# A change to a kernel

A Trainium2 kernel in raw Bass. Each change is traced through the code before it is run; then its result is given, and at the end why.

## The inputs

From the reference program:

~~~python
D_MODEL = 1024
BATCH = 1
SEQ = 512
DEPTH = 1
DEC_BATCH = 8
DEC_SEQ = 8
PAST_LEN = 4096
PAGE_SIZE = 128
D_MIX = D_MODEL
D_POOL = D_MIX // 2
D_CONV = D_MIX - D_POOL
POOL_WINDOWS = (2, 4, 8, 16)
N_POOL_GROUPS = len(POOL_WINDOWS)
POOL_GROUP = D_POOL // N_POOL_GROUPS
POOL_STATE = max(POOL_WINDOWS) - 1
CONV_HEADS = 8
CONV_HEAD_DIM = D_CONV // CONV_HEADS
CONV_W = 3
D_IN = D_POOL + 3 * D_CONV
N_EXPERT_GROUPS = 4
EXPERTS_PER_GROUP = 8
N_EXPERTS = N_EXPERT_GROUPS * EXPERTS_PER_GROUP
TOP_K_IN_GROUP = 2
D_EXPERT = D_MODEL // 2
DEEPNORM_ALPHA = (2.0 * DEPTH) ** 0.25
DEEPNORM_BETA = (8.0 * DEPTH) ** -0.25
LN_EPS = 1e-5
kernel_name = "hymba_pool_shortconv_hiermoe_step"
_drawn_inputs = setup_inputs
def setup_inputs(seed: int = 0) -> dict:
    key = jax.random.key(seed)
    ks = jax.random.split(key, 20)
    f32 = jnp.float32
    nrm = lambda k, shape, s: jax.random.normal(k, shape, f32) * s
    return {
        "x_prompt": nrm(ks[0], (BATCH, SEQ, D_MODEL), 1.0),
        "x_sample": nrm(ks[1], (DEC_BATCH, DEC_SEQ, D_MODEL), 1.0),
        "state_pool": nrm(ks[2], (DEC_BATCH, POOL_STATE, D_POOL), 1.0),
        "state_conv": nrm(ks[3], (DEC_BATCH, CONV_W - 1, D_CONV), 1.0),
        "w_in": nrm(ks[4], (D_MODEL, D_IN), D_MODEL ** -0.5),
        "w_pool_map": nrm(ks[5], (N_POOL_GROUPS, POOL_GROUP, POOL_GROUP), POOL_GROUP ** -0.5),
        "pool_scale": 1.0 + nrm(ks[6], (D_POOL,), 0.02),
        "conv_w": nrm(ks[7], (CONV_W, D_CONV), CONV_W ** -0.5),
        "w_out": nrm(ks[8], (D_MIX, D_MODEL), D_MIX ** -0.5 * DEEPNORM_BETA),
        "ln1_g": 1.0 + nrm(ks[9], (D_MODEL,), 0.02),
        "ln1_b": nrm(ks[10], (D_MODEL,), 0.02),
        "w_group": nrm(ks[11], (D_MODEL, N_EXPERT_GROUPS), D_MODEL ** -0.5),
        "b_group": nrm(ks[12], (N_EXPERT_GROUPS,), 0.01),
        "w_expert": nrm(ks[13], (D_MODEL, N_EXPERTS), D_MODEL ** -0.5),
        "b_expert": nrm(ks[14], (N_EXPERTS,), 0.01),
        "w1": nrm(ks[15], (N_EXPERTS, D_MODEL, D_EXPERT), D_MODEL ** -0.5),
        "w3": nrm(ks[16], (N_EXPERTS, D_MODEL, D_EXPERT), D_MODEL ** -0.5),
        "w2": nrm(ks[17], (N_EXPERTS, D_EXPERT, D_MODEL), D_EXPERT ** -0.5 * DEEPNORM_BETA),
        "ln2_g": 1.0 + nrm(ks[18], (D_MODEL,), 0.02),
        "ln2_b": nrm(ks[19], (D_MODEL,), 0.02),
    }
def setup_inputs(seed=0):
    import zlib
    import numpy as np
    out = dict(_drawn_inputs(seed))
    spreads = {}
    factors = {'pool_scale': 11.355, 'b_group': 8.0, 'b_expert': 22.51, 'ln2_g': 8.368, 'ln2_b': 8.213}
    for name, (base, spread) in spreads.items():
        noise = np.random.default_rng([zlib.crc32(name.encode()), seed]).standard_normal(out[name].shape)
        drawn = base * np.exp(spread * noise) if base else spread * noise
        out[name] = __import__('jax').numpy.asarray(drawn.astype(out[name].dtype))
    for name, factor in factors.items():
        out[name] = (out[name] * factor).astype(out[name].dtype)
    return out
~~~

## The kernel

This version passes the check below. Parts that the changes do not touch are left out, as marked.

~~~python
from contextlib import ExitStack
import concourse.bass as bass
from concourse import mybir
F32 = mybir.dt.float32
F32R = mybir.dt.float32r
BF16 = mybir.dt.bfloat16
I32 = mybir.dt.int32
ALU = mybir.AluOpType
ACT = mybir.ActivationFunctionType
AX = mybir.AxisListType
P = 128
D = 1024
KD = D // P
SEQ = 512
NB, NS = 8, 8
T = SEQ + NB * NS
HALF = T // 2
NT = 5
ROWS = [P, P, P, P, NB * NS]
DP = 512
# ... lines 21 to 28 left out
EG, EPG = 4, 8
E = EG * EPG
NR = EG + E
F = 512
KF = F // P
SLOTS = 64
XTILES = (2 * T) // SLOTS
TILES = E + 1 + XTILES
NQ = (T - 1) // SLOTS
ALPHA = 2.0 ** 0.25
EPS = 1e-5
PAIR = 2 * SLOTS
PAIRS = E // 2
EARLY_BLOCKS = 9
YR, ZR = 4, 4
FAR = 8192.0
BLK = KD * F
FH = F // 2
DH = D // 2
# ... lines 48 to 60 stand in the diff
    loads = []
    for t in range(E + 1):
        loads += [(kind, t) for kind in ("w1", "w3")]
        loads += [("w2", s) for s in ([t - 1] if t < STAGGERED else [t - 1, t] if t == STAGGERED else [t]) if s >= 0]
# ... lines 65 to 70 stand in the diff
def place(kind, t):
    n = PLACE[kind, SHARED if t == SHARED + 1 else t]
    return HOME[n], LANDED[n]
MORE = [HOME[n] for n in (-3, -2, -1)]
MORE_LANDED = [16 * HOME.count(b) for b in MORE]
def build(nc, x_prompt, x_sample, state_pool, state_conv, w_in, w_pool_map, pool_scale, conv_w, w_out,
          ln1_g, ln1_b, w_group, b_group, w_expert, b_expert, w1, w3, w2, ln2_g, ln2_b,
          y_prompt, y_sample, pool_prompt, conv_prompt, pool_sample, conv_sample):
    ctx = ExitStack()
    with ctx:
        def sem(name):
            return ctx.enter_context(nc.semaphore(name))
# ... lines 83 to 87 left out
        def at(name, offset, *shape, dt=F32):
            return nc.alloc_sbuf_tensor_at(name, [P, *shape], dt, offset=offset)
# ... lines 90 to 101 left out
        wout_part = [[at("w_out_high0", BLOCKS_AT + 4 * 6 * BLK, KD, DP, dt=F32R),
                      at("w_out_low0", BLOCKS_AT + 4 * 7 * BLK, KD, DP, dt=F32R)],
                     [at("w_out_high1", BLOCKS_AT, KD, DP, dt=F32R),
                      at("w_out_low1", BLOCKS_AT + 4 * 8 * BLK, KD, DP, dt=F32R)]]
        mix_low = at("mix_low", MIX_AT, KD, T, dt=F32R)
        mix_part = [mix_high, mix_low]
        io_flat = at("io", MIX_AT, 6 * D)[:, :]
        hot_first = at("hot_first", HOT_AT, 2, NT, SLOTS)
        hot = at("hot", HOT_AT, NT, PAIR)
        silu = at("silu", HOT_AT + 4 * NT * PAIR, FH)[:, :]
        final_row = at("final_row", HOT_AT + 4 * NT * PAIR + 4 * FH, TILES, dt=I32)
        sample_row = at("sample_row", HOT_AT + 4 * NT * PAIR + 4 * FH + 224, TILES, dt=I32)
# ... lines 114 to 118 left out
        def sb(name, shape, dt=F32):
            offset, n = small[0], {F32: 4, I32: 4, BF16: 2}[dt]
# ... lines 121 to 123 left out
            return nc.alloc_sbuf_tensor_at(name, shape, dt, offset=offset)
        equal_at = small[0]
        equal = sb("equal", [P, 2 * NT, SLOTS])
# ... lines 127 to 132 stand in the diff
        hT = sb("hT", [P, 2, P])[:, :, :]
        ye_mem = sb("ye", [P, 2, DH])
        ident = sb("ident", [P, P])
        before_at = small[0]
        before = sb("before", [P, P], BF16)
        order = nc.alloc_sbuf_tensor_at("order", [1, E], I32, offset=before_at)
        ones = sb("ones", [P, P], BF16)
        iota = sb("iota", [P, SLOTS])
        slots = sb("slots", [P, SLOTS], BF16)
        rev = sb("rev", [P, EPG])
        edges = sb("edges", [P, NQ])
        tokval = sb("tokval", [P, NT])
# ... lines 145 to 154 left out
        first_row = sb("first_row", [P, TILES], I32)
        slot_gate = sb("slot_gate", [P, TILES])
        slot_first = sb("slot_first", [P, TILES])
        extra = sb("extra", [1, XTILES + 1], I32)
        def block_at(b):
            return blocks[:, b, :]
        def in_block(b):
            return block_at(b).rearrange("p (k f) -> p k f", k=KD)
        def out_block(b):
            return block_at(b).rearrange("p (k d) -> p k d", k=KF)
        ye = [ye_mem[:, u, :] for u in range(2)] + [ye_more[:, u, :] for u in range(2)]
        prev = [prev_mem[:, w, :] for w in range(ZR)]
# ... lines 167 to 172 stand in the diff
        area = blocks[:, 5:7, :].rearrange("p a b -> p (a b)")
        vext = [area[:, i * VEXT:(i + 1) * VEXT] for i in range(2)]
        wsum = [area[:, (2 + i) * VEXT:(3 + i) * VEXT] for i in range(2)]
        pooled = area[:, 4 * VEXT:4 * VEXT + T]
        mixT = io_flat[:, 0:2 * NG * T].rearrange("p (j t) -> p j t", j=2 * NG)
        x1T = io_flat[:, NT * D:NT * D + D].rearrange("p (k t) -> p k t", k=KD)
        here = 2 * NG * T
        vtail = io_flat[:, here:here + NG * VTAIL].rearrange("p (j t) -> p j t", j=NG)
        here += NG * VTAIL
        poolT = io_flat[:, here:here + NG * NB * HIST].rearrange("p (j t) -> p j t", j=NG)
        here += NG * NB * HIST
        convT = io_flat[:, here:here + NG * NB * CHIST].rearrange("p (j t) -> p j t", j=NG)
        here += NG * NB * CHIST
        utail = io_flat[:, here:here + NG * UTAIL].rearrange("p (j t) -> p j t", j=NG)
        equal_flat = equal[:, :, :].rearrange("p a c -> p (a c)")
        pool_rows = ln1[:, 0, 0:DP]
        conv_rows = ln1[:, 0, DP:2 * DP]
        chan_rows = ln1[:, 1, 0:DP]
        counts = equal_flat[:, 0:HIST]
        xe = ln1[:, 0, :].rearrange("p (g d) -> p g d", g=2)
        xe_of = [xe, xe_odd[:, :, :]]
        xeT = ln1[:, 1, :].rearrange("p (k s) -> p k s", k=KD)
# ... lines 195 to 223 left out
        pos, quot, base, expert, tile_no, col, later, near, last_one = [take(NT * 2) for _ in range(9)]
        crowded, by_place, moved = take(E), take(E), take(E)
        busiest, found, shift = take(1), take(1), take(1)
# ... lines 227 to 233 stand in the diff
        value_loaded = [sem(f"value_loaded{c}") for c in range(NG)]
        win_loaded = [sem(f"win_loaded{c}") for c in range(1, 4)]
        wout_loaded = [sem(f"wout_loaded{h}") for h in range(2)]
# ... lines 237 to 240 left out
        fills_made = sem("fills_made")
# ... lines 242 to 248 left out
        in_act, in_dve = sem("in_act"), sem("in_dve")
# ... lines 250 to 255 left out
        tail_stored = sem("tail_stored")
        out_done, out_kept = sem("out_done"), sem("out_kept")
        x1_ready, x1_stored = sem("x1_ready"), sem("x1_stored")
# ... lines 259 to 262 left out
        logits_done, logits_kept = sem("logits_done"), sem("logits_kept")
        diff_ready, exp_ready = sem("diff_ready"), sem("exp_ready")
        mask_ready = sem("mask_ready")
# ... lines 266 to 271 stand in the diff
        fetched, xe_kept = sem("fetched"), sem("xe_kept")
        xe_turned, xeT_ready = sem("xe_turned"), sem("xeT_ready")
        h1_done = sem("h1_done")
# ... lines 275 to 277 left out
        y_filled = sem("y_filled")
# ... lines 279 to 295 left out
        def wait(eng, semaphore, value):
            if not (isinstance(value, int) and value == 0):
                eng.wait_ge(semaphore, value)
# ... lines 299 to 304 left out
        def _(sp):
# ... lines 306 to 323 left out
            sp.dma_start(win_b, win[:, :, 2 * DP:3 * DP]).then_inc(win_loaded[0], 16)
            sp.dma_start(w_router[:, :, 0:EG], w_group.rearrange("(p k) c -> p k c", k=KD)).then_inc(router_loaded, 16)
            sp.dma_start(w_router[:, :, EG:NR], w_expert.rearrange("(p k) c -> p k c", k=KD)).then_inc(router_loaded, 16)
            sp.dma_start(b_router[:, 0:EG], b_group.partition_broadcast(P)).then_inc(router_loaded, 16)
            sp.dma_start(b_router[:, EG:NR], b_expert.partition_broadcast(P)).then_inc(router_loaded, 16)
            sp.wait_ge(rows_kept, 2)
            sp.dma_start(ln1[:, 0, :], ln1_g.partition_broadcast(P)).then_inc(ln1_loaded, 16)
# ... lines 331 to 337 stand in the diff
                    sp.dma_start(in_block(b), src.rearrange("(p c) f -> p c f", c=KD)).then_inc(block_loaded[b], 16)
            def load_out(b, e):
                src = w2[e] if isinstance(e, int) else w2[bass.DynSlice(e, 1)].rearrange("e f d -> (e f) d")
                sp.dma_start(out_block(b).rearrange("p (g c) d -> p g c d", g=2),
                             src.rearrange("(g p c) d -> p g c d", g=2, c=KF // 2)).then_inc(block_loaded[b], 16)
            def block_free(n):
                kind, t = LOADS[n - EARLY_BLOCKS]
                sp.wait_ge({"w1": h1_done, "w3": h_done, "w2": y_done}[kind], t + 2 if t == SHARED else t + 1)
            chosen = {}
            def expert_of(t):
                p = t if t <= SHARED else t - 1
                if p < EARLY:
# ... lines 350 to 353 left out
            def load(n):
                kind, t = LOADS[n]
                if kind == "w3" and t == E:
                    e = expert_of(t)
                    src = w3[bass.DynSlice(e, 1)].rearrange("e d f -> (e d) f").rearrange("(p c) f -> p c f", c=KD)
                    for g, landed in ((0, block_loaded[HOME[n]]), (1, last_in_loaded)):
                        sp.dma_start(in_block(HOME[n])[:, g * KH:(g + 1) * KH, :],
                                     src[:, g * KH:(g + 1) * KH, :]).then_inc(landed, 16)
                elif kind == "w2" and t == E:
                    e = expert_of(t)
                    src = w2[bass.DynSlice(e, 1)].rearrange("e f d -> (e f) d").rearrange("(g p c) d -> p g c d", g=2, c=KF // 2)
                    for g, landed in ((0, block_loaded[HOME[n]]), (1, last_loaded)):
                        sp.dma_start(out_block(HOME[n])[:, 2 * g:2 * g + 2, :], src[:, g, :, :]).then_inc(landed, 16)
                elif kind == "w2":
                    load_out(HOME[n], expert_of(t))
                else:
                    load_in(HOME[n], {"w1": w1, "w3": w3}[kind], expert_of(t))
# ... lines 371 to 373 left out
            sp.dma_start(win_a, win[:, :, 3 * DP:4 * DP]).then_inc(win_loaded[1], 16)
            sp.wait_ge(w_low, 8)
            sp.dma_start(win_b, win[:, :, DP:2 * DP]).then_inc(win_loaded[2], 16)
# ... lines 377 to 381 left out
            load(1)
            load(2)
            sp.wait_ge(in_dve, 8)
            sp.wait_ge(utail_kept, NG)
            sp.wait_ge(tail_stored, 64)
            load(5)
            sp.wait_ge(out_done, NT)
            load(6)
            load(7)
            sp.wait_ge(out_done, 2 * NT)
            load(0)
# ... lines 393 to 411 stand in the diff
            n_more = sp.value_load(extra[0:1, XTILES:XTILES + 1], min_val=1, max_val=XTILES + 1)
            with sp.If(n_more > 1):
                with sp.Fori(1, n_more) as v:
                    sp.wait_ge(y_done, v + E)
                    e = sp.value_load(extra[0:1, bass.DynSlice(v - 1, 1)], min_val=0, max_val=E - 1)
                    load_in(MORE[0], w1, e)
# ... lines 418 to 420 left out
        def _(pe):
            x_view = x_tok[:, :, :].rearrange("p j (q k) -> p j k q", k=KD)
            pe.wait_ge(consts_made, 1)
            def turn_x(j):
                r = ROWS[j]
                pe.wait_ge(x_loaded[j], 16)
                for h in range(2):
# ... lines 428 to 430 left out
                    for i in range(4):
                        mm = pe.transpose(ps[:, b, i * r:(i + 1) * r], x_view[0:r, j, 4 * h + i, :], ident[0:r, 0:r])
                    mm.then_inc(x_turned, 1)
            for j in range(3):
                turn_x(j)
            def turn_rows():
                pe.wait_ge(rows_loaded, 80)
                for g in range(NG):
                    mm = pe.transpose(ps[:, 6, g * 120:(g + 1) * 120], pool_rows[0:120, g * P:(g + 1) * P],
                                      ident[0:120, 0:120])
                mm.then_inc(rows_turned, 1)
                for g in range(NG):
                    pe.transpose(ps[:, 7, g * 4:(g + 1) * 4], chan_rows[0:4, g * P:(g + 1) * P], ident[0:4, 0:4])
                    mm = pe.transpose(ps[:, 7, 16 + g * 16:32 + g * 16], conv_rows[0:16, g * P:(g + 1) * P],
                                      ident[0:16, 0:16])
                mm.then_inc(rows_turned, 1)
            def project(c):
# ... lines 448 to 453 left out
                for h in range(2):
# ... lines 455 to 459 left out
                    for i, (a, b) in enumerate(((0, 0), (0, 1), (1, 0))):
                        if a:
                            pe.wait_ge(w_low, c + 1)
                        for k in range(KD):
                            mm = pe.matmul(ps[:, 2 * (c % 2) + h, 0:HALF], w_part[a][:, c % 2, k, :],
                                           xT[b][:, k, h * HALF:(h + 1) * HALF], start=(i == 0 and k == 0),
                                           stop=(i == 2 and k == KD - 1))
                mm.then_inc(in_done, 1)
            def pool_map(g):
# ... lines 469 to 473 left out
                for h in range(2):
                    mm = pe.matmul(ps[:, 6 + h, 0:HALF], w_map[:, g, :], pooled[:, h * HALF:(h + 1) * HALF],
                                   start=True, stop=True)
                mm.then_inc(map_done, 1)
            def turn_tail(tail, n):
                for g in range(NG):
                    pe.transpose(ps[0:n, 4, g * P:(g + 1) * P], tail[:, g, 0:n], ident[:, :])
                    mm = pe.transpose(ps[0:NB * n, 5, g * P:(g + 1) * P], tail[:, g, n:n + NB * n], ident[:, :])
                mm.then_inc(tail_turned, 1)
# ... lines 483 to 502 left out
            def out_project(h, j):
# ... lines 504 to 511 left out
                for k in range(KD):
                    if o == 0:
                        pe.wait_ge(mix_is_low, k + 1)
                    for i, (a, b) in enumerate(((0, 0), (0, 1), (1, 0))):
                        mm = pe.matmul(ps[0:r, o % 4, :], mix_part[a][:, k, j * P:j * P + r],
                                       wout_part[h][b][:, k, :], start=(i == 0 and k == 0),
                                       stop=(i == 2 and k == KD - 1))
                mm.then_inc(out_done, 1)
            def turn_x1(j):
# ... lines 521 to 526 left out
                for k in range(KD):
                    mm = pe.transpose(ps[:, 4 + k // 4, (k % 4) * r:(k % 4 + 1) * r], x_view[0:r, j, k, :],
                                      ident[0:r, 0:r])
                    if k % 4 == 3:
                        mm.then_inc(x1_turned, 1)
# ... lines 532 to 534 left out
            def route(j):
# ... lines 536 to 539 left out
                for k in range(KD):
                    mm = pe.matmul(ps[0:r, 6 + j % 2, 0:NR], x1T[:, k, 0:r], w_router[:, k, :],
                                   start=(k == 0), stop=(k == KD - 1))
                mm.then_inc(logits_done, 1)
# ... lines 544 to 563 left out
            for i in range(NT):
                for j in range(i + 1):
                    r = ROWS[j]
                    mm = pe.matmul(ps[:, 5, i * E:(i + 1) * E], before[0:r, :] if j == i else ones[0:r, :],
                                   mask[0:r, j, :], start=(j == 0), stop=(j == i))
            mm.then_inc(pos_done, 1)
# ... lines 570 to 598 stand in the diff
                                       start=(j == 0), stop=(j == NT - 1))
# ... lines 600 to 606 stand in the diff
                v = xe_of[m % 2].rearrange("p g d -> p (g d)").rearrange("p (q c) -> p c q", c=KD)
                for g in range(2):
                    for c in range(KH):
                        mm = pe.transpose(ps[:, BXT[g], c * P:(c + 1) * P], v[:, g * KH + c, :], ident[:, :])
                    mm.then_inc(xe_turned, 1)
            def into_hidden(kind, b, loads, seq, i, halfway=None):
                done, bank = (h1_done, B1) if kind == "w1" else (h_done, B3)
                w = in_block(b)
                wait(pe, silu_ready if kind == "w1" else h_ready, seq)
                pe.wait_ge(block_loaded[b], loads)
                for k in range(KD):
                    if halfway and k == KH:
                        halfway()
                    x = xeT[:, k, i * SLOTS:(i + 1) * SLOTS]
                    for g in range(2):
                        mm = pe.matmul(ps[64 * g:64 * g + 64, bank, 0:FH], x, w[:, k, g * FH:(g + 1) * FH],
                                       start=(k == 0), stop=(k == KD - 1))
                mm.then_inc(done, 1)
            def turn_hidden(seq):
                pe.wait_ge(h_ready, seq + 1)
                wait(pe, hT_ready, seq)
                v = h_rows.rearrange("p (q c) -> p c q", c=2)
                for c in range(2):
                    mm = pe.transpose(ps[:, BHT, c * P:(c + 1) * P], v[:, c, :], ident[:, :])
                mm.then_inc(h_turned, 1)
            def down(b, loads, seq, halfway=None):
                w = out_block(b)
                pe.wait_ge(block_loaded[b], loads)
                wait(pe, y_kept, seq)
                pe.wait_ge(hT_ready, seq + 1)
                for k in range(KF):
                    if halfway and k == KF // 2:
                        halfway()
                    for g in range(2):
                        mm = pe.matmul(ps[64 * g:64 * g + 64, BY, :], hT[:, k % 2, k // 2 * SLOTS:(k // 2 + 1) * SLOTS],
# ... lines 642 to 658 stand in the diff
                if t % 2 == 0:
                    pe.wait_ge(xeT_ready, t + 2)
                into_hidden("w1", *place("w1", t), t, t % 2)
                if t <= STAGGERED:
                    turn_hidden(t - 1)
                into_hidden("w3", *place("w3", t), t, t % 2, last_in_half if t == E else None)
                if t % 2:
                    turn_pair((t + 1) // 2)
                if t <= STAGGERED:
                    down(*place("w2", t - 1), t - 1)
                if t % 2 == 0 and (t + 2) // 2 in PICKED:
# ... lines 670 to 674 left out
            def extra_tile(v):
                s = E + v
                into_hidden("w1", MORE[0], v * 16 + MORE_LANDED[0], s, 0)
                into_hidden("w3", MORE[1], v * 16 + MORE_LANDED[1], s, 0)
                turn_hidden(s)
                down(MORE[2], v * 16 + MORE_LANDED[2], s)
            def token_table():
                pe.wait_ge(table_rhs_ready, 1)
                for a in range(2 * NT):
                    for g in range(2):
                        mm = pe.matmul(ps[64 * g:64 * g + 64, 7, 0:3 * TILES], hot_col[:, a, :],
                                       slot_val[:, a, :, :].rearrange("p b c -> p (b c)"), start=(a == 0),
                                       stop=(a == 2 * NT - 1))
                mm.then_inc(table_done, 1)
# ... lines 689 to 697 left out
            with pe.If(n_more > 1):
                with pe.Fori(1, n_more) as v:
                    pe.wait_ge(more_fetched, v * 16)
                    pe.wait_ge(xeT_ready, v * 2 + 2 * PAIRS)
                    view = xe.rearrange("p g d -> p (g d)").rearrange("p (q c) -> p c q", c=KD)
                    for g in range(2):
                        for c in range(KH):
                            mm = pe.transpose(ps[:, BXT[g], c * P:(c + 1) * P], view[:, g * KH + c, :], ident[:, :])
                        mm.then_inc(xe_turned, 1)
                    pe.wait_ge(xeT_ready, v * 2 + (2 * PAIRS + 2))
                    extra_tile(v)
        @block.scalar
        def _(act):
            def copy(out, in_, **kw):
                return nc.scalar.activation(out, in_, ACT.Copy, **kw)
# ... lines 713 to 718 left out
            def high_of_w(c):
# ... lines 720 to 726 left out
                copy(w_part[0][:, c % 2, :, :], (win_a, win_b)[part % 2][:, :, g * P:(g + 1) * P]).then_inc(w_high, 1)
# ... lines 728 to 744 left out
            def keep_map(g):
                act.wait_ge(map_done, g + 1)
                nc.scalar.activation(mixT[:, g, 0:HALF], ps[:, 6, 0:HALF], ACT.Identity, scale=chan[:, g, 3:4])
                nc.scalar.activation(mixT[:, g, HALF:T], ps[:, 7, 0:HALF], ACT.Identity,
                                     scale=chan[:, g, 3:4]).then_inc(map_kept, 1)
            def keep_c(g):
# ... lines 751 to 753 left out
                copy(mixT[:, NG + g, HALF:T], ps[:, b + 1, 0:HALF]).then_inc(in_act, 1)
# ... lines 755 to 773 left out
            copy(wsum[1][0:NB * HIST, 0:DP], ps[0:NB * HIST, 5, :]).then_inc(tail_kept, 1)
            act.wait_ge(tail_kept, 1)
            act.dma_start(pool_prompt[0], wsum[0][0:HIST, 0:DP]).then_inc(tail_stored, 16)
            act.dma_start(pool_sample.rearrange("b h c -> (b h) c"), wsum[1][0:NB * HIST, 0:DP]).then_inc(tail_stored, 16)
# ... lines 778 to 780 left out
            def high_of_mix(k):
# ... lines 782 to 785 left out
                copy(mix_high[:, k, :], mixT[:, k, :]).then_inc(mix_is_high, 1)
            def high_of_wout(h):
# ... lines 788 to 790 left out
                copy(wout_part[h][0][:, :, :], (win_a, win_b)[h]).then_inc(wout_is_high, 1)
# ... lines 792 to 803 left out
            copy(equal_flat[0:NB * CHIST, 0:DP], ps[0:NB * CHIST, 5, :]).then_inc(tail_kept, 1)
            act.wait_ge(tail_kept, 2)
            act.dma_start(conv_prompt[0], pooled[0:CHIST, 0:DP]).then_inc(tail_stored, 16)
            act.dma_start(conv_sample.rearrange("b h c -> (b h) c"), equal_flat[0:NB * CHIST, 0:DP]).then_inc(tail_stored, 16)
            high_of_mix(7)
            high_of_wout(1)
            def keep_x1T(j):
                r = ROWS[j]
                for h in range(2):
# ... lines 813 to 815 left out
                    copy(x1T[:, 4 * h:4 * h + 4, 0:r],
                         ps[:, 4 + h, 0:4 * r].rearrange("p (k t) -> p k t", k=4)).then_inc(x1T_ready, 1)
            def deviation(n, r, eps_):
                act.wait_ge(var_ready, n + 1)
                nc.scalar.activation(std[0:r, :], mv[0:r, 1:2], ACT.Sqrt, bias=eps_[0:r, :]).then_inc(std_ready, 1)
# ... lines 821 to 823 left out
            for j in range(NT):
# ... lines 825 to 827 left out
                act.dma_start(x1_dram[j * P:j * P + ROWS[j], :], x_tok[0:ROWS[j], j, :]).then_inc(x1_stored, 16)
# ... lines 829 to 831 left out
            act.wait_ge(diff_ready, 2)
            nc.scalar.activation(top[:, 3, :], top[:, 2, :], ACT.Exp).then_inc(exp_ready, 1)
            def silu_of(seq):
# ... lines 835 to 848 stand in the diff
                    act.wait_ge(xe_turned, 2 * m + g + 1)
# ... lines 850 to 858 stand in the diff
                                                scale=slot_first[64 * i:64 * i + 64, bass.DynSlice(t, 1)])
                last.then_inc(y_filled, 1)
            def y_free(t):
                if t >= YR:
                    act.wait_ge(first_stored[t % 2], 16 * ((t - YR) // 2 + 1))
                    wait(act, prev_added, t - YR)
            def spread(t):
                act.wait_ge(var_ready, t + NT)
                nc.scalar.activation(std[:, :], rstd[:, 1, 1:2], ACT.Sqrt, bias=eps[:, 1:2]).then_inc(std_ready, 1)
# ... lines 868 to 891 stand in the diff
            for t in range(2, E):
                if t % 2 and (t + 1) // 2 in PICKED:
                    keep_xe((t + 1) // 2)
# ... lines 895 to 909 left out
            n_more = act.value_load(extra[0:1, XTILES:XTILES + 1], min_val=1, max_val=XTILES + 1)
            with act.If(n_more > 1):
                with act.Fori(1, n_more) as v:
                    keep_xeT(v + PAIRS)
# ... lines 914 to 920 left out
        def _(pool):
            g = nc.gpsimd
            g.memset(ident[:, :], 0.0).then_inc(fills_made, 1)
            g.memset(before[:, :], 1.0).then_inc(fills_made, 1)
            pool.wait_ge(fills_made, 2)
            g.affine_select(out=ident[:, :], in_=ident[:, :], compare_op=ALU.not_equal, fill=1.0, base=0,
                            pattern=[[-1, P]], channel_multiplier=1).then_inc(consts_made, 1)
            g.affine_select(out=before[:, :], in_=before[:, :], compare_op=ALU.is_gt, fill=0.0, base=0,
                            pattern=[[1, P]], channel_multiplier=-1)
            for i in range(2):
                g.memset(vext[i][:, 0:HIST], 0.0)
            g.iota(counts, [[1, HIST]], base=1, channel_multiplier=0,
                   allow_small_or_imprecise_dtypes=True).then_inc(fills_made, 1)
# ... lines 934 to 937 left out
            g.iota(iota[:, :], [[1, SLOTS]], base=0, channel_multiplier=0, allow_small_or_imprecise_dtypes=True)
            into = slots[:, :].rearrange("p (h e q o) -> p h e q o", h=2, e=8, q=2)
            g.iota(into[:, :, :, :, 0], [[32, 2], [1, 8], [16, 2]], base=0, channel_multiplier=0,
                   allow_small_or_imprecise_dtypes=True)
            g.iota(into[:, :, :, :, 1], [[32, 2], [-1, 8], [16, 2]], base=15, channel_multiplier=0,
# ... lines 943 to 951 stand in the diff
                v = vext[c % 2]
                pool.wait_ge(in_act, c + 1)
                g.tensor_copy(vtail[:, c, 0:HIST], v[:, PV - HIST:PV])
                pool.wait_ge(pooled_ready, c + 1)
# ... lines 956 to 965 left out
            def store_first(u, idx):
                return g.indirect_dma_start(out=first_rows[:, :], out_offset=rows_at(idx), in_=ye[u], in_offset=None,
# ... lines 968 to 977 left out
            def fetch(m):
                pool.wait_ge(xe_turned, 2 * m - 2)
                pool.wait_ge(y_filled, 2 * m - 2)
                rows_of(xe_of[m % 2], pair_row[:, m:m + 1]).then_inc(x_fetched[m % 2], 16)
            def rows_of(x, idx):
                return g.indirect_dma_start(out=x.rearrange("p g d -> p (g d)"), out_offset=None, in_=x1_dram[:, :],
                                            in_offset=rows_at(idx), bounds_check=last_token, oob_is_err=False)
# ... lines 985 to 987 left out
            def load(t):
                w = (t - 1) % ZR
                pool.wait_ge(first_stored[(t - 1) % 2], 16 * ((t - 1) // 2 + 1))
                wait(pool, final_stored[w], 32 * ((t - 1) // ZR))
                load_prev(w, final_row[:, t:t + 1]).then_inc(prev_loaded[w], 16)
# ... lines 993 to 995 left out
                send_prompt(w, final_row[:, t:t + 1]).then_inc(final_stored[w], 16)
                send_sample(w, sample_row[:, t:t + 1]).then_inc(final_stored[w], 16)
            last_row = pool.to_reg(2 * T - 1)
# ... lines 999 to 1009 stand in the diff
            store(0)
            pool.wait_ge(prev_cleared, 2)
            for t in range(2, E):
                if t < E - 1:
                    load(t - 1)
                store(t - 1)
                if t == E - 1:
                    load(t - 1)
                if t % 2 == 0 and t // 2 + 2 <= PAIRS and t // 2 + 2 not in PICKED:
# ... lines 1019 to 1021 left out
            load(E - 1)
            store(E - 1)
            send(E - 2)
            load(E)
# ... lines 1026 to 1028 left out
            n_more = pool.value_load(extra[0:1, XTILES:XTILES + 1], min_val=1, max_val=XTILES + 1)
            for w in range(ZR):
                pool.wait_ge(final_stored[w], 32 * (E // ZR))
            with pool.If(n_more > 1):
                store(E)
                with pool.Fori(1, n_more) as v:
# ... lines 1035 to 1037 left out
                    g.tensor_copy(row_idx[1][:, 1:2], token_row[:, bass.DynSlice(v + E, 1)]).then_inc(index_ready, 1)
                    pool.wait_ge(index_ready, v * 4)
                    pool.wait_ge(xe_turned, v * 2 + 2 * PAIRS)
                    pool.wait_ge(y_filled, v + E)
                    pool.sem_inc(issued, 1)
                    rows_of(xe, row_idx[1][:, 1:2]).then_inc(more_fetched, 16)
# ... lines 1044 to 1056 left out
        def _(dve):
# ... lines 1058 to 1060 left out
            def settled(ins):
                steps[0] += 1
                ins.then_inc(step, 1)
                dve.wait_ge(step, steps[0])
# ... lines 1065 to 1090 left out
            dve.wait_ge(fills_made, 3)
# ... lines 1092 to 1228 left out
            for k in range(2):
                last = v.tensor_tensor(picked[:, :, k, :].rearrange("p n (g e) -> p n g e", g=EG),
# ... lines 1231 to 1242 left out
            for i in range(2):
                last = v.scalar_tensor_tensor(slot_of[:, i, :], pos_of[:, :, i], 1.0, mask[:, :, i], ALU.add, ALU.mult)
            settled(last)
            settled(v.tensor_scalar(first_slot[:, :], first_slot[:, :], -1.0, None, ALU.add))
            for i in range(2):
                v.tensor_tensor(hot_first[:, i, :, :], slots[:, :].unsqueeze(1).to_broadcast([P, NT, SLOTS]),
                                slot_of[:, i, :].unsqueeze(2).to_broadcast([P, NT, SLOTS]), ALU.is_equal).then_inc(hot_ready, 1)
            settled(v.tensor_tensor(prod, pick, row(iota[:, 0:E], A), ALU.mult))
            settled(v.tensor_reduce(expert, prod, AX.X, ALU.add))
            dve.wait_ge(tail_stored, 64)
# ... lines 1253 to 1292 left out
            v.tensor_tensor(hot_col, row(slots[:, :], A), col.unsqueeze(2).to_broadcast([P, A, SLOTS]), ALU.is_equal)
            settled(v.tensor_tensor(hot_tile, row(iota[:, 0:TILES], A),
                                    tile_no.unsqueeze(2).to_broadcast([P, A, TILES]), ALU.is_equal))
# ... lines 1296 to 1299 left out
            for k in range(2):
                last = v.tensor_tensor(after[:, :, k], seq_no[:, :, k], seq_no[:, :, 1 - k], ALU.is_gt)
            settled(last)
            for k in range(2):
                last = v.tensor_tensor(after[:, :, k], after[:, :, k], tokval[:, :], ALU.mult)
            settled(last)
            for k in range(2):
                v.tensor_tensor(val5[:, :, k, 0, :], hot4[:, :, k, :],
                                tokval[:, :].unsqueeze(2).to_broadcast([P, NT, TILES]), ALU.mult)
                v.tensor_tensor(val5[:, :, k, 2, :], hot4[:, :, k, :],
                                after[:, :, k].unsqueeze(2).to_broadcast([P, NT, TILES]), ALU.mult)
                last = v.tensor_tensor(val5[:, :, k, 1, :], hot4[:, :, k, :],
                                       gates[:, :, k].unsqueeze(2).to_broadcast([P, NT, TILES]), ALU.mult)
            last.then_inc(table_rhs_ready, 1)
# ... lines 1314 to 1322 stand in the diff
                                                   ALU.is_equal, ALU.mult))
                    of = slot.rearrange("p (n k) -> p k n", k=2)
                    settled(v.scalar_tensor_tensor(one, of[:, 0, :], -1.0, of[:, 1, :], ALU.add, ALU.add))
                    last = v.tensor_tensor(hot[:, :, i * SLOTS:(i + 1) * SLOTS],
                                           slots[:, :].unsqueeze(1).to_broadcast([P, NT, SLOTS]),
                                           one.unsqueeze(2).to_broadcast([P, NT, SLOTS]), ALU.is_equal)
                last.then_inc(hot_ready, 1)
# ... lines 1330 to 1337 left out
            def add_y(u, seq):
                dve.wait_ge(y_filled, seq + 1)
                dve.wait_ge(y_done, seq + 1)
                v.tensor_tensor(ye[u], ye[u], ps[:, BY, :], ALU.add).then_inc(y_kept, 1)
# ... lines 1342 to 1370 left out
            def last_final():
                u, w = E % YR, (E - 1) % ZR
                dve.wait_ge(prev_loaded[w], 16 * ((E - 1) // ZR + 1))
                dve.wait_ge(y_filled, E + 1)
                settled(v.tensor_tensor(prev[w], prev[w], ye[u], ALU.add))
                dve.wait_ge(y_done, E + 1)
                settled(v.tensor_tensor(prev[w], prev[w], ps[:, BY, :], ALU.add))
                norm2(E, w, settled)
                v.tensor_tensor(ye[u], ye[u], ps[:, BY, :], ALU.add).then_inc(y_kept, 1)
                dve.sem_inc(prev_added, 1)
            products(0)
            swapped(iota[0:1, 0:E], by_place[0:1], moved[0:1])
            v.tensor_copy(order[0:1, :], by_place[0:1]).then_inc(order_ready, 1)
            v.tensor_scalar(slot_first[:, :], again, 0.0, None, ALU.is_equal)
# ... lines 1385 to 1397 stand in the diff
            settled(v.scalar_tensor_tensor(first_row[:, :], none, FAR, line, ALU.mult, ALU.add))
            settled(v.tensor_scalar(none, far, float(2 * SEQ), FAR, ALU.is_lt, ALU.mult))
            settled(v.scalar_tensor_tensor(sample_row[:, :], far, -float(2 * SEQ), none, ALU.add, ALU.add))
            keep_hT(0)
            settled(v.tensor_tensor(over[0:1], upto[0:1].unsqueeze(1).to_broadcast([1, XTILES, E]),
                                    iota[0:1, 0:XTILES].unsqueeze(2).to_broadcast([1, XTILES, E]), ALU.is_le))
            settled(v.tensor_reduce(over_n[0:1], over[0:1], AX.X, ALU.add))
            v.tensor_scalar(extra[0:1, 0:XTILES], over_n[0:1], float(E - 1), None, ALU.min)
            settled(v.tensor_scalar(near[0:1, 0:1], upto[0:1, E - 1:E], found[0:1], 1.0, ALU.subtract, ALU.add))
            settled(v.tensor_copy(extra[0:1, XTILES:XTILES + 1], near[0:1, 0:1]))
            dve.sem_inc(extra_ready, 1)
            dve.sem_inc(table_ready, 1)
# ... lines 1410 to 1462 left out
~~~

## The check

Each version is built for the chip and then run in the instruction-level simulator with its race detector on. The run must end, and the outputs must be finite and agree with the reference within bounds. A version can fail by a data race, a semaphore race, a deadlock, NaN or inf, wrong values, a read of memory that it has not written, or a refusal by the build. The simulator fills memory that was never written with NaN and refuses most reads of bytes that still belong to an earlier tile.

## Change 1, to the kernel above

~~~diff
--- before.py
+++ after.py
@@ -48,13 +48,14 @@
 KH = KD // 2
 B1, B3, BY, BHT = 0, 1, 2, 5
 BX, BXT = (3, 6), (4, 7)
+SECOND = (4, 6)
 BASE = 16512
 X_AT = BASE
 BLOCKS_AT = X_AT + 4 * NT * D
 MIX_AT = BLOCKS_AT + 4 * 9 * BLK
 HOT_AT = MIX_AT + 4 * NT * D
 SMALL_AT = HOT_AT + 4 * D
-EARLY = 4
+EARLY = 5
 SHARED = 8
 STAGGERED = E - 2
 def order_of_loads():
@@ -65,6 +66,7 @@
     return [(kind, t) for kind, t in loads if t != SHARED + 1]
 LOADS = order_of_loads()
 PLACE = {load: n for n, load in enumerate(LOADS)}
+ORDERED = PLACE["w1", EARLY]
 HOME = [n % EARLY_BLOCKS for n in range(len(LOADS))]
 LANDED = [16 * (n // EARLY_BLOCKS + 1) for n in range(len(LOADS))]
 PICKED = list(range(3, PAIRS, 2))
@@ -127,6 +129,7 @@
         token_row = nc.alloc_sbuf_tensor_at("token_row", [P, TILES], I32, offset=equal_at)
         pair_row = nc.alloc_sbuf_tensor_at("pair_row", [P, PAIRS + 1], I32, offset=equal_at + 224)
         pick_at = nc.alloc_sbuf_tensor_at("pick_at", [P, 5, 2 * NT], F32, offset=equal_at + 416)
+        second_row = nc.alloc_sbuf_tensor_at("second_row", [P, 1], I32, offset=equal_at + 384)
         row_idx = [nc.alloc_sbuf_tensor_at(f"row_idx{j}", [P, 2], I32, offset=equal_at + 320 + 32 * j) for j in range(2)]
         ln1 = sb("ln1", [P, 2, D])
         h_rows = sb("h_rows", [P, FH])[:, :]
@@ -167,6 +170,7 @@
         ye_flat = ye_mem[:, :, :].rearrange("p a b -> p (a b)")
         w_map = ye_flat[:, 0:NG * P].rearrange("p (g e) -> p g e", g=NG)
         w_router = ye_flat[:, DP:DP + KD * NR].rearrange("p (k c) -> p k c", k=KD)
+        far_val = ye_flat[:, 2 * DP - NT:2 * DP]
         b_router = ye_flat[:, DP + KD * NR:DP + KD * NR + NR]
         win_a = blocks[:, 7, :].rearrange("p (k c) -> p k c", k=KD)
         win_b = blocks[:, 8, :].rearrange("p (k c) -> p k c", k=KD)
@@ -227,7 +231,7 @@
         hot_col = io_flat[:, 0:640].rearrange("p (a c) -> p a c", a=10)
         hot_tile = io_flat[:, 640:640 + 10 * TILES].rearrange("p (a c) -> p a c", a=10)
         slot_val = io_flat[:, 1152:1152 + 30 * TILES].rearrange("p (a b c) -> p a b c", a=10, b=3)
-        over = io_flat[:, 2688:2688 + XTILES * E].rearrange("p (a e) -> p a e", a=XTILES)
+        over = io_flat[:, 0:XTILES * E].rearrange("p (a e) -> p a e", a=XTILES)
         over_n = take(XTILES)
         ps = ctx.enter_context(nc.psum_tensor("ps", [P, 8, 512], F32))
         x_loaded = [sem(f"x_loaded{j}") for j in range(NT)]
@@ -266,6 +270,8 @@
         pos_done, count_done = sem("pos_done"), sem("count_done")
         table_rhs_ready = sem("table_rhs_ready")
         table_done, table_ready = sem("table_done"), sem("table_ready")
+        second_indexed, second_row_ready = sem("second_indexed"), sem("second_row_ready")
+        second_fetched, pairs_ready = sem("second_fetched"), sem("pairs_ready")
         extra_ready, order_ready = sem("extra_ready"), sem("order_ready")
         block_loaded = [sem(f"block_loaded{b}") for b in range(EARLY_BLOCKS)]
         hot_ready = sem("hot_ready")
@@ -331,7 +337,7 @@
             sp.dma_start(ln1[:, 1, :], ln1_b.partition_broadcast(P)).then_inc(ln1_loaded, 16)
             def load_in(b, w, e):
                 src = w[e] if isinstance(e, int) else w[bass.DynSlice(e, 1)].rearrange("e d f -> (e d) f")
-                if isinstance(e, int) and e < 2:
+                if isinstance(e, int) and e == 0:
                     sp.dma_start(in_block(b).rearrange("p (g c) f -> p g c f", g=2),
                                  src.rearrange("(g p c) f -> p g c f", g=2, c=KH)).then_inc(block_loaded[b], 16)
                 else:
@@ -393,19 +399,16 @@
             load(3)
             load(4)
             load(8)
-            for n in range(EARLY_BLOCKS, EARLY_BLOCKS + 2):
+            for n in range(EARLY_BLOCKS, ORDERED):
                 block_free(n)
                 load(n)
             sp.wait_ge(order_ready, 1)
-            for n in range(EARLY_BLOCKS + 2, EARLY_BLOCKS + 4):
-                block_free(n)
-                load(n)
             sp.wait_ge(table_ready, 1)
             for g in range(2):
                 half = slice(g * DH, (g + 1) * DH)
                 sp.dma_start(ln2[64 * g:64 * g + 64, 0, :], ln2_g[half].partition_broadcast(SLOTS)).then_inc(ln2_loaded, 16)
                 sp.dma_start(ln2[64 * g:64 * g + 64, 1, :], ln2_b[half].partition_broadcast(SLOTS)).then_inc(ln2_loaded, 16)
-            for n in range(EARLY_BLOCKS + 4, len(LOADS)):
+            for n in range(ORDERED, len(LOADS)):
                 block_free(n)
                 load(n)
             sp.wait_ge(extra_ready, 1)
@@ -570,29 +573,38 @@
             for j in range(NT):
                 mm = pe.matmul(ps[:, 6, 0:E], ones[0:ROWS[j], :], mask[0:ROWS[j], j, :], start=(j == 0), stop=(j == NT - 1))
             mm.then_inc(count_done, 1)
-            def fetch_first(i, before_last=None):
-                pe.wait_ge(hot_ready, i + 1)
-                if i:
-                    pe.wait_ge(xe_kept, i)
-                    pe.wait_ge(y_filled, i)
+            def fetch_first():
+                pe.wait_ge(hot_ready, 1)
                 for j in range(NT):
-                    if before_last and j == NT - 1:
-                        before_last()
+                    if j == 2:
+                        pe.wait_ge(hot_ready, 2)
+                        for i in range(NT):
+                            mm = pe.matmul(ps[64:P, BY, 0:1], hot_first[:, 1, i, :], far_val[:, i:i + 1],
+                                           start=(i == 0), stop=(i == NT - 1))
+                        mm.then_inc(second_indexed, 1)
                     for g in range(2):
-                        mm = pe.matmul(ps[64 * g:64 * g + 64, BX[0], :], hot_first[:, i, j, :],
+                        mm = pe.matmul(ps[64 * g:64 * g + 64, BX[0], :], hot_first[:, 0, j, :],
                                        x_tok[:, j, g * DH:(g + 1) * DH], start=(j == 0), stop=(j == NT - 1))
                 mm.then_inc(fetched, 1)
-            def turn_first(i):
-                pe.wait_ge(xe_kept, i + 1)
-                v = xe[:, 0, :].rearrange("p (q c) -> p c q", c=KH)
+            def turn_first():
+                pe.wait_ge(y_filled, 1)
+                v = ye[0].rearrange("p (q c) -> p c q", c=KH)
                 for c in range(KH):
                     mm = pe.transpose(ps[:, BXT[0], c * P:(c + 1) * P], v[:, c, :], ident[:, :])
+                mm.then_inc(xe_turned, 1)
+            def turn_second():
+                pe.wait_ge(second_fetched, 16)
+                pe.wait_ge(xeT_ready, 1)
+                v = xe.rearrange("p g d -> p (g d)").rearrange("p (q c) -> p c q", c=KD)
+                for g in range(2):
+                    for c in range(KH):
+                        mm = pe.transpose(ps[:, SECOND[g], c * P:(c + 1) * P], v[:, g * KH + c, :], ident[:, :])
                 mm.then_inc(xe_turned, 1)
             def pick_pair(m):
                 n = PICKED.index(m)
                 pe.wait_ge(hot_ready, n + 3)
-                pe.wait_ge(xe_kept, 2 * n + 2)
-                pe.wait_ge(y_filled, 2)
+                wait(pe, xe_kept, 2 * n)
+                pe.wait_ge(y_filled, 1)
                 for g in range(2):
                     for j in range(NT):
                         mm = pe.matmul(ps[:, BX[g], :], hot[:, j, :], x_tok[:, j, g * DH:(g + 1) * DH],
@@ -600,7 +612,7 @@
                     mm.then_inc(fetched, 1)
             def turn_pair(m):
                 if m in PICKED:
-                    pe.wait_ge(xe_kept, 2 * PICKED.index(m) + 4)
+                    pe.wait_ge(xe_kept, 2 * PICKED.index(m) + 2)
                 else:
                     pe.wait_ge(x_fetched[m % 2], 16 * ((m + 1) // 2))
                 pe.wait_ge(xeT_ready, 2 * m)
@@ -642,17 +654,19 @@
                                        w[:, k, g * DH:(g + 1) * DH], start=(k == 0), stop=(k == KF - 1))
                 mm.then_inc(y_done, 1)
             def first_tiles():
-                fetch_first(0)
-                turn_first(0)
+                fetch_first()
+                turn_first()
                 pe.wait_ge(xeT_ready, 1)
                 into_hidden("w1", *place("w1", 0), 0, 0)
                 into_hidden("w3", *place("w3", 0), 0, 0)
+                pe.wait_ge(table_rhs_ready, 1)
+                turn_second()
                 token_table()
-                fetch_first(1, lambda: turn_hidden(0))
-                down(*place("w2", 0), 0, lambda: turn_first(1))
                 pe.wait_ge(xeT_ready, 2)
                 into_hidden("w1", *place("w1", 1), 1, 1)
+                turn_hidden(0)
                 into_hidden("w3", *place("w3", 1), 1, 1)
+                down(*place("w2", 0), 0)
                 pe.wait_ge(table_ready, 1)
                 turn_pair(1)
             def tile(t):
@@ -835,14 +849,22 @@
                 wait(act, h_ready, seq)
                 act.wait_ge(h1_done, seq + 1)
                 nc.scalar.activation(silu, ps[:, B1, 0:FH], ACT.Silu).then_inc(silu_ready, 1)
-            def keep_xe_first(i):
-                act.wait_ge(fetched, i + 1)
-                copy(xe[:, 0, :], ps[:, BX[0], :]).then_inc(xe_kept, 1)
-            def keep_xeT_first(i):
-                act.wait_ge(xe_turned, i + 1)
+            def keep_second_row():
+                act.wait_ge(tail_stored, 64)
+                copy(second_row[0:SLOTS, :], tokval[0:SLOTS, 0:1], scale=0.0, bias=FAR).then_inc(second_row_ready, 1)
+                act.wait_ge(second_indexed, 1)
+                copy(second_row[64:P, :], ps[64:P, BY, 0:1], bias=FAR).then_inc(second_row_ready, 1)
+            def keep_xeT_first():
+                act.wait_ge(xe_turned, 1)
                 for h in range(2):
-                    last = copy(xeT[:, h * KH:(h + 1) * KH, i * SLOTS:(i + 1) * SLOTS],
+                    last = copy(xeT[:, h * KH:(h + 1) * KH, 0:SLOTS],
                                 ps[:, BXT[0], :].rearrange("p (c g s) -> p c g s", c=KH, g=2)[:, :, h, :])
+                last.then_inc(xeT_ready, 1)
+            def keep_xeT_second():
+                act.wait_ge(xe_turned, 2)
+                for g in range(2):
+                    last = copy(xeT[:, g * KH:(g + 1) * KH, SLOTS:PAIR],
+                                ps[:, SECOND[g], :].rearrange("p (c s) -> p c s", c=KH)[:, :, SLOTS:PAIR])
                 last.then_inc(xeT_ready, 1)
             def keep_xeT(m):
                 for g in range(2):
@@ -850,9 +872,8 @@
                     copy(xeT[:, g * KH:(g + 1) * KH, :],
                          ps[:, BXT[g], :].rearrange("p (c s) -> p c s", c=KH)).then_inc(xeT_ready, 1)
             def fill_first():
+                act.wait_ge(fetched, 1)
                 copy(ye[0], ps[:, BX[0], :]).then_inc(y_filled, 1)
-            def fill_second():
-                nc.scalar.activation(ye[1], ps[:, BX[0], :], ACT.Identity, scale=slot_first[:, 1:2]).then_inc(y_filled, 1)
             def fill_y(u, x, i, t):
                 for g in range(2):
                     last = nc.scalar.activation(ye[u][64 * g:64 * g + 64, :], x[64 * i:64 * i + 64, g, :], ACT.Identity,
@@ -868,24 +889,23 @@
             def keep_xe(m):
                 act.wait_ge(xe_turned, 2 * m - 2)
                 for g in range(2):
-                    act.wait_ge(fetched, 2 * PICKED.index(m) + g + 3)
+                    act.wait_ge(fetched, 2 * PICKED.index(m) + g + 2)
                     copy(xe_of[1][:, g, :], ps[:, BX[g], :]).then_inc(xe_kept, 1)
             def fill(m, i):
                 if m in PICKED:
-                    act.wait_ge(xe_kept, 2 * PICKED.index(m) + 4)
+                    act.wait_ge(xe_kept, 2 * PICKED.index(m) + 2)
                 else:
                     act.wait_ge(x_fetched[m % 2], 16 * ((m + 1) // 2))
                 y_free(2 * m + i)
                 fill_y((2 * m + i) % YR, xe_of[m % 2], i, 2 * m + i)
-            keep_xe_first(0)
+            keep_second_row()
             fill_first()
-            keep_xeT_first(0)
+            keep_xeT_first()
             silu_of(0)
-            keep_xe_first(1)
-            keep_xeT_first(1)
+            keep_xeT_second()
             silu_of(1)
             act.wait_ge(table_ready, 1)
-            fill_second()
+            fill_y(1, xe, 1, 1)
             keep_xeT(1)
             fill(1, 0)
             fill(1, 1)
@@ -943,9 +963,12 @@
                    allow_small_or_imprecise_dtypes=True)
             g.iota(rev[:, :], [[-1, EPG]], base=EPG, channel_multiplier=0, allow_small_or_imprecise_dtypes=True)
             g.iota(edges[:, :], [[SLOTS, NQ]], base=SLOTS, channel_multiplier=0, allow_small_or_imprecise_dtypes=True)
+            g.iota(far_val, [[P, NT]], base=-int(FAR), channel_multiplier=1, allow_small_or_imprecise_dtypes=True)
             g.iota(tokval[:, :], [[P, NT]], base=1, channel_multiplier=1,
                    allow_small_or_imprecise_dtypes=True).then_inc(fills_made, 1)
             pool.wait_ge(fills_made, 4)
+            g.memset(far_val[64:P, NT - 1:NT], 0.0).then_inc(fills_made, 1)
+            pool.wait_ge(fills_made, 5)
             g.memset(tokval[64:P, NT - 1:NT], 0.0).then_inc(consts_made, 1)
             pool.wait_ge(consts_made, 2)
             for c in range(NG):
@@ -999,11 +1022,15 @@
             last_prompt_row = pool.to_reg(2 * SEQ - 1)
             last_sample_row = pool.to_reg(2 * NB * NS - 1)
             last_token = pool.to_reg(T - 1)
-            pool.wait_ge(table_ready, 1)
+            pool.wait_ge(second_row_ready, 2)
+            pool.wait_ge(x1_stored, 16 * NT)
+            rows_of(xe, second_row[:, :]).then_inc(second_fetched, 16)
+            pool.wait_ge(table_done, 1)
             g.memset(xe_odd[:, :, :], 0.0).then_inc(prev_cleared, 1)
             pool.wait_ge(prev_cleared, 1)
-            pool.wait_ge(x1_stored, 16 * NT)
+            pool.wait_ge(pairs_ready, 2)
             fetch(1)
+            pool.wait_ge(table_ready, 1)
             g.memset(prev_mem[:, :, :], 0.0).then_inc(prev_cleared, 1)
             fetch(2)
             pool.wait_ge(first_cleared, 16 * NT)
@@ -1314,9 +1341,15 @@
             dve.wait_ge(table_done, 1)
             token, again = ps[:, 7, 0:TILES], ps[:, 7, 2 * TILES:3 * TILES]
             none, line, far = [past_cnt.rearrange("p e q -> p (e q)")[:, i * TILES:(i + 1) * TILES] for i in range(3)]
+            settled(v.tensor_scalar(none, token, 0.0, FAR, ALU.is_equal, ALU.mult))
+            settled(v.scalar_tensor_tensor(none, token, -1.0, none, ALU.add, ALU.add))
+            for i in range(2):
+                half = slice(64 * i, 64 * i + 64)
+                v.tensor_copy(pair_row[half, :], none[half, i:i + 2 * PAIRS + 1:2]).then_inc(pairs_ready, 1)
+            v.tensor_copy(token_row[:, :], none)
             settled(v.tensor_copy(slot_gate[:, :], ps[:, 7, TILES:2 * TILES]))
             def make_hot(m):
-                dve.wait_ge(fetched, 2 * PICKED.index(m) + 2)
+                dve.wait_ge(fetched, 2 * PICKED.index(m) + 1)
                 for i in range(2):
                     slot, one = pick_at[:, 2 + i, :], pick_at[:, 4, i * NT:(i + 1) * NT]
                     settled(v.scalar_tensor_tensor(slot, pick_at[:, 0, :], float(2 * m + i), pick_at[:, 1, :],
@@ -1385,13 +1418,6 @@
             v.tensor_copy(line, token)
             settled(v.tensor_scalar(far, again, 2.0, row_shift[:, :], ALU.mult, ALU.add))
             settled(v.scalar_tensor_tensor(far, slot_first[:, :], FAR, far, ALU.mult, ALU.add))
-            settled(v.tensor_scalar(none, line, 0.0, FAR, ALU.is_equal, ALU.mult))
-            settled(v.scalar_tensor_tensor(none, line, -1.0, none, ALU.add, ALU.add))
-            v.tensor_copy(token_row[:, :], none)
-            for i in range(2):
-                half = slice(64 * i, 64 * i + 64)
-                last = v.tensor_copy(pair_row[half, :], none[half, i:i + 2 * PAIRS + 1:2])
-            settled(last)
             settled(v.tensor_tensor(none, line, again, ALU.is_equal))
             v.tensor_copy(final_row[:, :], far)
             settled(v.tensor_scalar(line, line, 2.0, row_shift[:, :], ALU.mult, ALU.add))
~~~

### Trace

1. The hunks in order:
- `SECOND = (4, 6)` names PSUM banks; `EARLY` goes 4 to 5; `ORDERED` is added.
- `second_row` is placed at `equal_at + 384`; `far_val` takes the last NT words of `ye_flat`; `over` moves to io words 0:576.
- Four semaphores are new.
- `load_in` splits the rows only for expert 0.
- The SP load loops merge.
- PE: the tile 1 gather becomes an index matmul into bank BY, and the new `turn_second` uses banks 4 and 6. `xe_kept` offsets fall by 2, and `first_tiles` is reordered.
- ACT: `keep_second_row` and `keep_xeT_second` are new. Tile 0 goes straight to `ye[0]`, and `fill_y(1, xe, 1, 1)` is used. `fetched` offsets fall by 1.
- Pool: iota and memset of `far_val`, an indirect gather into `xe`, and an earlier `fetch(1)`.
- DVE: `pair_row` and `token_row` are written right after `table_done`.

2. Load order. LOADS is w1 0, w3 0, w1 1, w3 1, w2 0, w1 2, w3 2, w2 1, w1 3 (n=8), w3 3, w2 2, w1 4 (11), w3 4 (12), w2 3 (13), w1 5 (14). So ORDERED=14, and n=9..13 need only experts 2, 3 and 4, all static with EARLY=5. `block_free` asks h1_done 1, h_done 1, h1_done 2, h_done 2, y_done 1. All five come from tiles 0 and 1, whose blocks n=0..4 were issued before. None needs `ln2`, which is now issued after y_done 1. From n=14 on, `order_ready` has been waited for. The lines that build `order` are partly left out.

3. Do the weight and activation layouts agree? For expert 0, row = 512g+4p+c, and `turn_first` views `ye[0]` with c=KH: the same layout. Expert 1 now loads row = 8p+c. `turn_second` views `xe` as "(q c)" with c=KD and puts chunk g*KH+c in `SECOND[g]`; ACT copies columns 64:128 into `xeT[:, g*KH:(g+1)*KH, 64:128]`. The rows match.

4. Index values. `far_val[p,i]` = 128i+p-8192, with partitions 64..127 of i=4 set to 0. A slot holding token n sums to n-8192, and ACT adds 8192 to give n. An empty slot gives 8192, beyond `last_token` = 575, and is dropped. The lower half gets 0*tokval+8192, also dropped. Token 575 gives 512+63-8192 = -7617, exact in fp32. The matmul output is partitions 64:128 of bank 2, one column, both operands F32, K=128. Legal.

5. Bytes. `second_row` is 384..388 of the `equal` area. `token_row` ends at 204, `pair_row` is 224..292, `row_idx` 320..328 and 352..360, `pick_at` starts at 416. No overlap. The stored conv tail also lies there, and ACT waits `tail_stored` 64 before writing. `far_val` is words 1019..1023; `b_router` ends at 512+288+36 = 836. `ye[1]` covers it, but its fill comes after `second_indexed`, for which ACT waited.

6. `fills_made`: the tokval iota makes 4, the far_val memset 5, and the DVE wait of 3 is unaffected. The far_val iota stands before the tokval iota on Pool and both touch every partition; the memset follows wait 4. Pool's later tail copies feed PE's tail transposes before PE reads `far_val`.

7. Banks. BY is written for `second_indexed` and read by ACT. The next BY write is `down(0)`, behind xeT_ready 1, which ACT raises after that read. The index group sits in bank 2 while the gather accumulates in bank 3, so the start flags do not meet. Bank 4 is rewritten by `turn_second` after xeT_ready 1. Bank 6 held counts read by DVE; the new `pe.wait_ge(table_rhs_ready, 1)` comes first, and table numbering needs those counts. The exact read is in left-out lines. `turn_pair(1)` writes 4 and 7 after xeT_ready 2 and table_ready 1. `pick_pair(3)` uses 3 and 6 after y_filled 1, and xeT_ready 2 had been waited for too.

8. Is there a cycle? PE emits `second_indexed` and `fetched` 1; ACT then gives second_row_ready 2 and y_filled 1; PE turns tile 0, ACT raises xeT_ready 1, PE runs w1 0 and w3 0. Pool gathers without needing the table. PE then sees second_fetched 16, turns, and makes the table. ACT raises xeT_ready 2 after `silu_of(0)`. DVE passes table_done and runs `products(0)`, giving h_ready 1. PE runs w1 1 with silu_ready 1, then `turn_hidden(0)`, and DVE's `keep_hT(0)` can finish and reach table_ready. `down(0)` needs hT_ready 1 and its loaded weight block. No cycle.

9. Does the early gather overwrite live `ln1`? Pool waits x1_stored 80, and every stored row had been normalized, so the gains are finished with. The dropped rows keep finite gains; the identity transpose stays finite, and only columns 64:128 are used. PE reads `xe` after second_fetched 16, and ACT's fill follows xe_turned 2. `fetch(2)` waits xe_turned 2 and y_filled 2. An empty slot of tile 1 now fills `ye[1]` with gains; its row index is far and its gate is zero.

10. Counts. Fetched: first 1, pair 3 gives 2 and 3, pair 5 gives 4 and 5. `keep_xe` waits 2*0+0+2 = 2 and then 3. `make_hot` waits 1, then 3, and the last (pair 15, index 6) waits 13 = 1+12. `xe_kept` is 2 after pair 3, 4 after pair 5, and `turn_pair` and `fill` wait 2 and 4. `pick_pair` waits 0 (skipped), then 2. `hot_ready` stays n+3. `hot` overlays `hot_first`; fetched 1 comes after the index matmuls on PE, whose matmuls complete in order.

11. Is the table move safe? DVE writes `none` from `token`, one PSUM input each, under `settled`. Slices 0:33:2 and 1:34:2 have 17 entries, matching PAIRS+1. Two increments meet pairs_ready 2. `token_row` is copied before `none` is rewritten. The old block is removed, and later `none` starts from `line` and `again`. In past_cnt, 288 words hold 3*51 = 153.

12. `xe_odd` is now zeroed at table_done rather than table_ready. PE has finished reading `hot_col` and `slot_val` by then. DVE still writes `over` afterwards, which now sits at 0:576, overlaying `hot_col`; `prev_mem` is cleared and `ye_more` filled only after table_ready. The offset of `xe_odd` and the base of `take` are in left-out lines, so only that stays open.

13. ACT work: Copy with an immediate scale and bias into I32, at partitions 0 and 64, with PSUM read by ScalarE. The Trainium skill's ScalarE page, "ScalarE: Activation LUTs", gives scale and bias as immediates.

14. The riskiest new access is the gather into `xe`, closed by `pool.wait_ge(x1_stored, 16 * NT)` and `pe.wait_ge(second_fetched, 16)`. What remains is the unseen placement of `xe_odd` against DVE scratch. The printed lines show no fault, so the forecast is a pass.

Verdict before the run: it passes the check (chance of passing: 79 in 100).

### Result

The version passed the check. It also gave the right result on a Trainium2 chip.

## Why change 1 passed

A near version failed with a data race:

~~~text
RaceCondition: Serialization hazard (Pool instruction with Q7 core 0 writing SBUF partitions 64-79 then Pool instruction with Q7 core 4 writing SBUF partitions 64-79): the earlier instruction is Pool instruction #25 and engine Pool is only synchronized with Pool instructions through #24 when the current instruction issues; two Q7 cores both reading, or both writing, the same 16 SBUF partitions at the same time can corrupt data and hang the Pool engine (seen on trn2 hardware). Make the Pool engine wait for the earlier instruction's completion before it issues the current one.
Earlier instruction:
I-4876 :  PL Memset out=[dt.float32@ye_81_set+66559:[[1024, 64], [1, 1]]] mode=Const constant=0 
[cut]
~~~

From that version to this one:

~~~diff
--- before.py
+++ after.py
@@ -968,6 +968,7 @@
                    allow_small_or_imprecise_dtypes=True).then_inc(fills_made, 1)
             pool.wait_ge(fills_made, 4)
+            g.memset(far_val[64:P, NT - 1:NT], 0.0).then_inc(fills_made, 1)
+            pool.wait_ge(fills_made, 5)
             g.memset(tokval[64:P, NT - 1:NT], 0.0).then_inc(consts_made, 1)
-            g.memset(far_val[64:P, NT - 1:NT], 0.0)
             pool.wait_ge(consts_made, 2)
             for c in range(NG):
~~~

The riskiest spot is on Pool. `g.memset(far_val[64:P, NT - 1:NT], 0.0)` starts at partition 64, so Q7 core 0 writes partitions 64-79. An instruction that starts at partition 0 uses core 4 for those partitions. The Trainium skill's GPSIMD page says program order does not hold the Q7 cores against each other.

In the near version this memset stood after the `tokval` memset and had no increment. `pool.wait_ge(consts_made, 2)` therefore ended only at the `tokval` memset. That fits the message: the earlier instruction is Pool #25, a Memset of one column over 64 partitions, while Pool is synchronized "only through #24". The message is cut before it shows the later instruction. It is likely the first `g.tensor_copy(vtail[:, c, 0:HIST], ...)`, which starts at partition 0; its wait on `in_act` does not cover the memset.

In this version the memset carries `.then_inc(fills_made, 1)`, and `pool.wait_ge(fills_made, 5)` follows it. The `tokval` memset then ends behind `pool.wait_ge(consts_made, 2)`, so both partition-64 writes finish before the loop. The deciding rule comes from the message, which calls the hazard seen on trn2. No chip run of the near version is given. The gather into `xe` is held by `pool.wait_ge(x1_stored, 16 * NT)` and `pe.wait_ge(second_fetched, 16)`.

The trace in hindsight. The forecast was right. Step 6 came nearest: it recorded "the far_val memset 5", but it tested only counts and readers, and never the Q7 cores of a start at partition 64. The real risk was left unclosed.

Step 11 has no printed support for "In past_cnt, 288 words": the declaration of `past_cnt` is left out. `NQ` is (576-1)//64 = 8, so a shape of `E` by `NQ` would hold 32 x 8 = 256 words; 3 x 51 = 153 words fit either way.

Steps 2, 7 and 12 leaned on left-out lines: the building of `order`, the read of bank 6, and the place of `xe_odd`. The pass shows no fault there in the simulator, and the chip run gave the right result.

To carry over. When a Pool compute instruction that starts at a partition other than 0 is added, check that a Pool wait on its own or a later Pool compute instruction's completion, or an explicit Pool drain, stands before the next Pool instruction whose cores map differently onto the same partitions and that likewise writes, or likewise reads, them.
